# A change to a kernel

A Trainium2 kernel in raw Bass for eight cores. Each change is traced through the code before it is run; then its result is given, and at the end why.

## The inputs

From the reference program:

~~~python
D_MODEL = 1024
BATCH = 4
SEQ = 4096
DEPTH = 1
CHUNK = 64
LEFT_CHUNKS = 8
BAND = (LEFT_CHUNKS + 1) * CHUNK
D_MIX = D_MODEL
D_ATTN = D_MIX // 2
HEAD_DIM = 64
N_HEADS = D_ATTN // HEAD_DIM
D_CONV = D_MIX - D_ATTN
CONV_GROUPS = 8
CONV_WIDTH = 31
MAX_REL = 128
D_FF = 2816
D_IN = 3 * D_ATTN + 2 * D_CONV
EPS = 1e-6
NEG_INF = -1e30
kernel_name = "hymba_conformer_chunk_attn_conv_block"
def setup_inputs(seed: int = 0) -> dict:
    key = jax.random.key(seed)
    ks = jax.random.split(key, 20)
    L = DEPTH
    f32 = jnp.float32
    def normal(k, shape, scale):
        return jax.random.normal(k, shape, f32) * scale
    def gain(k, shape):
        return 1.0 + 0.02 * jax.random.normal(k, shape, f32)
    return {
        "x": jax.random.normal(ks[0], (BATCH, SEQ, D_MODEL), f32),
        "ffn1_norm": gain(ks[1], (L, D_MODEL)),
        "ffn1_gate": normal(ks[2], (L, D_MODEL, D_FF), D_MODEL ** -0.5),
        "ffn1_up": normal(ks[3], (L, D_MODEL, D_FF), D_MODEL ** -0.5),
        "ffn1_down": normal(ks[4], (L, D_FF, D_MODEL), D_FF ** -0.5),
        "mix_norm": gain(ks[5], (L, D_MODEL)),
        "w_in": normal(ks[6], (L, D_MODEL, D_IN), D_MODEL ** -0.5),
        "rel_bias": normal(ks[7], (L, 2 * MAX_REL + 1, N_HEADS), 0.1),
        "dw_kernel": normal(ks[8], (L, CONV_WIDTH, D_CONV), CONV_WIDTH ** -0.5),
        "dw_bias": normal(ks[9], (L, D_CONV), 0.02),
        "conv_ln_g": gain(ks[10], (L, D_CONV)),
        "conv_ln_b": normal(ks[11], (L, D_CONV), 0.02),
        "w_out": normal(ks[12], (L, D_MIX, D_MODEL), D_MIX ** -0.5),
        "ffn2_norm": gain(ks[13], (L, D_MODEL)),
        "ffn2_gate": normal(ks[14], (L, D_MODEL, D_FF), D_MODEL ** -0.5),
        "ffn2_up": normal(ks[15], (L, D_MODEL, D_FF), D_MODEL ** -0.5),
        "ffn2_down": normal(ks[16], (L, D_FF, D_MODEL), D_FF ** -0.5),
        "final_norm": gain(ks[17], (D_MODEL,)),
    }
~~~

## The kernel

This version passes the check below. Parts that the changes do not touch are left out, as marked.

~~~python
import numpy as np
from contextlib import ExitStack
import concourse.bass as bass
import concourse.mybir as mybir
from concourse.bass_utils import run_bass_kernel_spmd
F32 = mybir.dt.float32
BF16 = mybir.dt.bfloat16
AF = mybir.ActivationFunctionType
ALU = mybir.AluOpType
D = 1024
DFF = 2816
EPS = 1e-6
HALF = [(0, 12), (12, 10)]
CS_GAIN = 0
CS_DWB = 32
CS_LNG = 48
CS_LNB = 64
CS_RB = 80
CS_HV = 88
CS_N = 96
CC_S = 0
CC_I = 576
CC_N = 608
FB = [[(0, 1, 2), (1, 2)], [(3, 4), (3, 4)]]
OWN = [(1, 2), (3, 4)]
XS = [0, 1, 2, 0, 1]
HS = [0, 1, 2, 0, 2]
KS = [0, 1, 2, 0, 1]
STEPS = [
# ... lines 30 to 35 left out
FACTOR = [(0, 128, 256), (0, 256, 128), None, (256, 512, 128), (0, 384, 0)]
BEYOND = [(448,), (), (64, 448), (192,), ()]
def blk(b):
    return (b - 1) % 2
# ... lines 40 to 43 left out
    def scores(upto):
        nonlocal nq
        while nq < min(upto, 40):
            out.append(("qk",) + steps[nq])
            nq += 1
    def norm(e):
        b, j, s = steps[e]
        out.append(("nl", b, j))
        out.append(("at", b, j))
# ... lines 53 to 71 left out
def make_plan():
    P = []
    def gu(f, b, pc, f2):
        P.append(("gu", f, b, pc, f2))
        P.append(("gs", f, b, pc, f2))
        P.append(("gm", f, b, pc, f2))
    def sq(w, b, *kcs):
        P.extend(("sq", w, b, k) for k in kcs)
    def st(w, b, *kcs):
        P.extend(("st", w, b, k) for k in kcs)
    def rs(w, b):
        P.append(("rs", w, b))
    def ap(w, b, *kcs):
        P.extend(("ap", w, b, k) for k in kcs)
    def ffn(sb, f):
        bs = FB[sb][f]
        if sb == 0 and f == 0:
            sq(0, 1, 0, 1, 2, 3)
            gu(0, 0, 0, 0)
            st(0, 1, 0, 1, 2, 3)
            sq(0, 1, 4, 5, 6, 7)
            gu(0, 0, 0, 1)
            st(0, 1, 4, 5, 6, 7)
            rs(0, 1)
            ap(0, 1, *range(8))
            for f2 in range(2):
                gu(0, 1, 0, f2)
            for b in (0, 1):
                for f2 in range(2):
                    gu(0, b, 1, f2)
            k = 0
            for b in (0, 1):
                for f2 in range(2):
                    if k < 8:
                        sq(0, 2, k, k + 1, k + 2, k + 3)
                    gu(0, b, 2, f2)
# ... lines 108 to 156 left out
        for hf, (f0, nf) in enumerate(HALF):
# ... lines 158 to 167 left out
    def dn(f, b, hf, dg, dm2):
        P.append(("dn", f, b, hf, dg, dm2))
        P.append(("rr", f, b, hf, dg, dm2))
# ... lines 171 to 187 left out
    def last_down(sb, f, bs):
        nw = 1 if f == 0 else 3
        P.append(("tl",))
        for dm2 in range(2):
            for b in bs:
                dn(f, b, 1, 0, dm2)
        for bi, b in enumerate(bs):
            a = bs[bi - 1] if bi > 0 else None
            for i in range(6):
                if a is not None and i == 0:
                    sq(nw, a, 6, 7)
                sq(nw, b, i)
                dn(f, b, 1, 1 + i // 2, i % 2)
                if a is not None and i == 0:
                    st(nw, a, 6, 7)
                    rs(nw, a)
                st(nw, b, i)
                if a is not None and 1 <= i <= 4:
                    ap(nw, a, 2 * i - 2, 2 * i - 1)
                    if i == 4 and nw == 3:
                        P.append(("so", a))
    def last_norm(w, b):
        sq(w, b, 6, 7)
        st(w, b, 6, 7)
        rs(w, b)
        ap(w, b, *range(8))
        P.append(("so", b))
    def uc(b, c):
        P.extend([("uc", b, c), ("us", b, c), ("um", b, c)])
    def mix(sb):
# ... lines 218 to 305 left out
    def conv(sb, n):
        P.extend([("cv", sb, n), ("ce", sb, n), ("cb", sb, n)])
        if n + 5 < 16:
            P.append(("tb", sb, n + 5))
        if n >= 2:
            P.append(("cx", sb, n - 2))
    P.append(("tl",))
    sq(0, 0, 0)
    for k in range(8):
        if k < 7:
            sq(0, 0, k + 1)
        st(0, 0, k)
    rs(0, 0)
    ap(0, 0, *range(8))
    ffn(0, 0)
    mix(0)
    ffn(0, 1)
    last_norm(3, 2)
    ffn(1, 0)
    mix(1)
    ffn(1, 1)
    last_norm(3, 4)
    return P
PLAN = make_plan()
def sb_of(b):
    return 0 if b < 3 else 1
def build_nc():
    nc = bass.Bass("TRN2", target_bir_lowering=False)
    def din(name, shape):
        return nc.dram_tensor(name, list(shape), F32, kind="ExternalInput").ap()
    xin_d = din("xin", [5, 128, 4096])
# ... lines 337 to 344 left out
    gmv_d = [[nc.dram_tensor("gmv%d%d" % (sb, i), [128, 4, 528], BF16).ap() for i in range(2)] for sb in range(2)]
    cmv_d = [nc.dram_tensor("cmv%d" % sb, [128, 4, 1024], BF16).ap() for sb in range(2)]
    yout_d = nc.dram_tensor("yout", [4, 128, 4096], F32, kind="ExternalOutput").ap()
    with ExitStack() as es:
        def sb_t(name, shape, dt):
            return es.enter_context(nc.sbuf_tensor(name, list(shape), dt))
        def sem(name):
            return es.enter_context(nc.semaphore(name))
        xres = sb_t("xres", [128, 3, 8, 512], F32)
        gur = sb_t("gur", [128, 3, 4096], BF16)
        dr = sb_t("dr", [128, 6144], BF16)
        kT = sb_t("kT", [128, 3, 4, 512], BF16)
        V = sb_t("V", [128, 3, 4, 4, 192], BF16)
# ... lines 358 to 361 left out
        E = sb_t("E", [128, 8, 384], BF16)
        sq = sb_t("sq", [128, 4, 512], BF16)
        rstd = sb_t("rstd", [128, 2, 512], F32)
        cs = sb_t("cs_sb", [128, CS_N], F32)
        onesS = sb_t("onesS", [128, 128], BF16)
        ones5 = sb_t("ones5", [128, 128], BF16)
        hb = sb_t("hb", [128, 3, 8, 512], BF16)
# ... lines 369 to 371 left out
        sp2 = [es.enter_context(nc.psum_tensor("psS%d" % i, [128, 2, 512], F32)) for i in range(2)]
        pso = [es.enter_context(nc.psum_tensor("psO%d" % i, [128, 512], F32)) for i in range(4)]
        ps = [sp2[0][:, 0, :], sp2[0][:, 1, :], sp2[1][:, 0, :], sp2[1][:, 1, :]] + [t[:, :] for t in pso]
        def carve(off, nbytes, dt):
            a = scr[:, off // 4:(off + nbytes) // 4]
            return a if dt is F32 else a.bitcast(dt)
        AT = carve(0, 36864, BF16).rearrange("p (b f t) -> p b f t", b=3, f=12)
# ... lines 379 to 384 left out
        rr = carve(33024, 4096, F32).rearrange("p (i t) -> p i t", i=2)
# ... lines 386 to 388 left out
        mean_sb = tmp[:, 0, 0:256]
        var_sb = tmp[:, 0, 256:512]
        ocp = tmp[:, 1, :]
        s_cs = sem("s_cs")
        s_cc = sem("s_cc")
        s_bias = sem("s_bias")
        s_x = [[sem("s_x%d%s" % (i, p)) for p in "ab"] for i in range(3)]
        s_o = [[sem("s_o%d%s" % (i, p)) for p in "ab"] for i in range(3)]
        s_gu = [sem("s_gu%d" % i) for i in range(3)]
        s_d = [sem("s_d%d" % i) for i in range(3)]
        s_gp = [sem("s_gp%d" % i) for i in range(2)]
        s_gw = [sem("s_gw%d" % i) for i in range(2)]
        s_co = sem("s_co")
        s_cw = sem("s_cw")
        s_f = [sem("s_f%d" % i) for i in range(4)]
        st_mm = sem("st_mm")
        pr_mm = sem("pr_mm")
        dn_mm = sem("dn_mm")
        pj_mm = sem("pj_mm")
        qk_mm = sem("qk_mm")
        pv_mm = sem("pv_mm")
# ... lines 410 to 412 left out
        a_sq = sem("a_sq")
        a_ln = sem("a_ln")
        a_rs = sem("a_rs")
# ... lines 416 to 426 left out
        v_set = sem("v_set")
        v_ap = sem("v_ap")
        v_pr = sem("v_pr")
        v_rr = sem("v_rr")
# ... lines 431 to 441 left out
        v_ls = sem("v_ls")
        v_lx = sem("v_lx")
        v_wr = sem("v_wr")
        N = {}
        count = {}
        for it in PLAN:
            kind = {"uc": "gu", "us": "silu", "gs": "silu", "um": "gm"}.get(it[0], it[0])
            if kind == "wo":
                if 3 in it[3]:
                    N[("wo", it[1], it[2])] = count.get("wo", 0)
                    count["wo"] = count.get("wo", 0) + 1
                continue
            key = it
# ... lines 455 to 462 left out
                kind = "pea" if it[-1] % 2 == 0 else "pev"
                N[key + ("by",)] = kind
            N[key] = count.get(kind, 0)
            count[kind] = count.get(kind, 0) + 1
        def norm_n(w, b):
            return N["rs", w, b]
        def evac(h, key):
            key = ("pe",) + key
            h.wait_ge(a_pj if N[key + ("by",)] == "pea" else v_pj, N[key] + 1)
        GU_LOADS = []
        D_LOADS = []
        GU_FREE = []
        D_FREE = []
# ... lines 476 to 488 left out
        GU_SB = 29
        def gu_at(sb, f, pc):
            return GU_SB * sb + 18 * f + pc
        def gu_wait(h, p):
            h.wait_ge(s_gu[p % 3], 16 * (p // 3 + 1))
        def d_wait(h, p):
            h.wait_ge(s_d[p % 3], 16 * (p // 3 + 1))
        def d_buf(p):
            if p % 3 == 2:
                return gP[:, :, :, :].rearrange("p q c t -> p (q c t)")[:, 0:3072]
            return dr[:, (p % 3) * 3072:(p % 3 + 1) * 3072]
        def values(slot, tt):
            return V[:, slot, tt, :, :].rearrange("p j (x d) -> p j x d", x=3)[:, :, 0:3:2, :]
        def key_tile(b, m):
            return (KS[b - 1], m + 4) if m < 0 else (KS[b], m)
        def pe(h):
            seen = set()
            def first(*key):
                new = key not in seen
                seen.add(key)
                return new
            h.wait_ge(v_set, 1)
            for it in PLAN:
                kind = it[0]
                if kind == "st":
                    w, b, kc = it[1:]
                    i = norm_n(w, b)
                    bank = 6 + i % 2
                    if kc == 0:
                        if w == 2 and b in (1, 3):
                            h.wait_ge(v_wr, N["wr", b, 7] + 1)
                        elif i >= 2:
                            h.wait_ge(a_ln, i - 1)
                    h.wait_ge(a_sq, N["sq", w, b, kc] + 1)
                    h.matmul(ps[bank], lhsT=onesS[:, :], rhs=sq[:, N["sq", w, b, kc] % 4, :], start=(kc == 0),
                             stop=(kc == 7)).then_inc(st_mm, 1)
                elif kind == "gu":
                    f, b, pc, f2 = it[1:]
                    sb = sb_of(b)
                    u = N[it]
                    p = gu_at(sb, f, pc)
                    wv = gur[:, p % 3, :].rearrange("p (u k c) -> p u k c", u=2, k=8)
                    if first("gl", p):
                        gu_wait(h, p)
                    if u >= 2:
                        h.wait_ge(v_pr, u - 1)
                    if f == 1 and b == OWN[sb][0] and pc == 0:
                        h.wait_ge(v_wr, N["wr", OWN[sb][1], 5 + 2 * f2] + 1)
                    new = first("gu", f, b)
                    i = norm_n(0 if f == 0 else 2, b)
                    for half in range(2):
                        for kc in range(8):
                            if new and half == 0:
                                h.wait_ge(v_ap, 8 * i + kc + 1)
                            mm = h.matmul(ps[2 * (u % 2) + half], lhsT=wv[:, half, kc, f2 * 128:(f2 + 1) * 128],
                                          rhs=hb[:, HS[b], kc, :], start=(kc == 0), stop=(kc == 7))
                        mm.then_inc(pr_mm, 1)
                elif kind == "dn":
                    f, b, hf, dg, dm2 = it[1:]
# ... lines 548 to 552 left out
                    if first("dl", p):
                        d_wait(h, p)
                    if first("dn", f, b, hf):
                        h.wait_ge(v_pr, N["gu", f, b, (f0 + nf) // 2 - 1, 1] + 1)
                    if f == 1 and hf == 0 and dg == 0 and dm2 == 0:
                        h.wait_ge(v_oc, N["oc", OWN[sb][1], 3] + 1)
                        h.wait_ge(a_nl, 2 * (N["nl", OWN[sb][1], 3] + 1))
                    if w >= 2:
                        h.wait_ge(v_rr, w - 1)
                    a = FB[sb][f].index(b)
                    for fl in range(nf):
                        mm = h.matmul(ps[4 + w % 2], lhsT=wv[:, fl, dm2 * 128:(dm2 + 1) * 128],
                                      rhs=AT[:, a, fl, :], start=(fl == 0), stop=(fl == nf - 1))
                    mm.then_inc(dn_mm, 1)
                elif kind == "uc":
                    b, c = it[1:]
                    sb = sb_of(b)
                    u = N[it]
                    p = gu_at(sb, 0, 11 + c // 2)
                    wv = gur[:, p % 3, :].rearrange("p (k c) -> p k c", k=8)
                    if first("gl", p):
                        gu_wait(h, p)
                    h.wait_ge(v_pr, u - 1)
                    new = first("uc", b)
                    c0 = 448 if b == 0 else 0
                    for ab in range(2):
                        col = ((c % 2) * 2 + ab) * 128
                        for kc in range(8):
                            if new and ab == 0:
                                h.wait_ge(v_ap, 8 * norm_n(1, b) + kc + 1)
                            mm = h.matmul(ps[2 * (u % 2) + ab][:, 0:512 - c0], lhsT=wv[:, kc, col:col + 128],
                                          rhs=hb[:, HS[b], kc, c0:512], start=(kc == 0), stop=(kc == 7))
                        mm.then_inc(pr_mm, 1)
                elif kind == "pj":
                    b, which, j, bank, part = it[1:]
# ... lines 588 to 674 left out
                elif kind == "wo":
# ... lines 676 to 699 left out
                            rhs = coC[sb][:, :, kc - 4, blk(b) * 128:(blk(b) + 1) * 128].rearrange(
                                "p h (k t) -> p k h t", k=8)
                        mm = h.matmul(ps[bank], lhsT=wv[:, kc, (d % 4) * 128:(d % 4 + 1) * 128], rhs=rhs,
                                      start=(kc == 4), stop=(kc == 3))
                    if kcs[-1] == 3:
                        mm.then_inc(wo_mm, 1)
        PJ_USED = {}
        used = {}
        for it in PLAN:
            if it[0] == "pj" and it[5] == 0:
                PJ_USED[N[it[:4]]] = used.get(it[4])
                used[it[4]] = it[1:4]
        DN_BEFORE = [N["rr", 0, 0, 1, 3, 1] + 1, N["rr", 0, 4, 1, 3, 1] + 1]
        def act(h):
            h.wait_ge(s_cs, 16)
            h.wait_ge(v_set, 1)
            tl = 0
            for it in PLAN:
                kind = it[0]
                if kind == "tl":
                    if tl:
                        h.wait_ge(a_tl, tl)
                    tl += 1
                    h.activation(out=tiny[:, 1:2], in_=tiny[:, 0:1], func=AF.Ln).then_inc(a_tl, 1)
                elif kind == "ts":
                    h.wait_ge(a_tl, tl)
                    tl += 1
                    h.activation(out=tiny[:, 1:2], in_=tiny[:, 0:1], func=AF.Silu).then_inc(a_tl, 1)
                elif kind == "sq":
                    w, b, kc = it[1:]
                    q = N[it]
                    if w == 0:
                        h.wait_ge(s_x[XS[b]][kc // 4], 16 * (sb_of(b) + 1))
                    elif w == 2:
                        h.wait_ge(v_wr, N["wr", b, kc] + 1)
                    else:
                        h.wait_ge(v_rr, N["rr", w // 2, b, 1, kc // 2, kc % 2] + 1)
                    if q >= 4:
                        h.wait_ge(st_mm, q - 3)
                    h.activation(out=sq[:, q % 4, :], in_=xres[:, XS[b], kc, :], func=AF.Square).then_inc(a_sq, 1)
                elif kind == "rs":
                    w, b = it[1:]
                    i = norm_n(w, b)
                    rt = rstd[:, i % 2, :]
                    h.wait_ge(st_mm, N["st", w, b, 7] + 1)
                    if i >= 2:
                        h.wait_ge(v_ap, 8 * (i - 1))
                    h.activation(out=rt, in_=ps[6 + i % 2], func=AF.Ln, bias=EPS).then_inc(a_ln, 1)
                    h.wait_ge(a_ln, i + 1)
                    h.activation(out=rt, in_=rt, func=AF.Exp, scale=-0.5).then_inc(a_rs, 1)
                elif kind == "gs":
                    f, b, pc, f2 = it[1:]
                    u = N[it]
                    h.wait_ge(pr_mm, 2 * u + 1)
                    if u >= 2:
                        h.wait_ge(v_pr, u - 1)
                    h.activation(out=tmp[:, u % 2, :], in_=ps[2 * (u % 2)], func=AF.Silu).then_inc(a_pr, 1)
                elif kind == "us":
                    b, c = it[1:]
# ... lines 759 to 787 left out
                elif kind == "nl":
# ... lines 789 to 794 left out
                    h.wait_ge(a_nl, 2 * (a + 1))
                    h.activation(out=rr[:, a % 2, :], in_=rr[:, a % 2, :], func=AF.Exp, scale=-1.0).then_inc(a_nr, 1)
                elif kind == "lr":
                    sb = it[1]
                    h.wait_ge(v_lm, 4 * (sb + 1))
                    h.activation(out=var_sb, in_=var_sb, func=AF.Ln, bias=EPS).then_inc(a_lv, 1)
                    h.wait_ge(a_lv, sb + 1)
                    h.activation(out=var_sb, in_=var_sb, func=AF.Exp, scale=-0.5).then_inc(a_lr, 1)
                elif kind == "cb":
                    sb, n = it[1:]
                    k = N[it]
                    h.wait_ge(v_ce, k + 1)
                    if k >= 4:
                        h.wait_ge(cx_mm, k - 3)
                    h.copy(out=cb2[:, n % 4, 0, :], in_=acc[sb][:, n, :]).then_inc(a_cb, 1)
                    h.activation(out=cb2[:, n % 4, 1, :], in_=acc[sb][:, n, :], func=AF.Square).then_inc(a_cb, 1)
                elif kind == "lc":
                    sb, c = it[1:]
                    h.wait_ge(v_lx, 4 * sb + c + 1)
                    for q in range(4):
                        n = 4 * c + q
                        h.activation(out=coP[:, q, c, :], in_=acc[sb][:, n, :], func=AF.Silu,
                                     bias=cs[:, CS_LNB + n:CS_LNB + n + 1],
                                     scale=cs[:, CS_LNG + n:CS_LNG + n + 1]).then_inc(a_lc, 1)
        PJ_BANK = {it[1:4]: it[4] for it in PLAN if it[0] == "pj"}
        def dve(h):
            h.memset(V[:, 1:3, :, :, 64:128], 1.0)
            h.memset(ones5[:, :], 0.0)
            h.memset(tiny[:, :], 1.0)
            h.memset(onesS[:, :], 1.0 / 1024).then_inc(v_set, 1)
            h.wait_ge(v_set, 1)
            for p in range(4):
                h.memset(ones5[p * 32:(p + 1) * 32, p * 32:(p + 1) * 32], 1.0 / 512)
            h.wait_ge(s_cs, 16)
            h.tensor_copy(out=V[:, 0, :, :, 64:128].rearrange("p a j d -> p (a j) d"),
                          in_=cs[:, CS_HV:CS_HV + 1].unsqueeze(2).broadcast_to([128, 16, 64]))
            for it in PLAN:
                kind = it[0]
                if kind == "ap":
                    w, b, kc = it[1:]
                    i = norm_n(w, b)
                    if kc == 0:
                        h.wait_ge(a_rs, i + 1)
                    gain = cs[:, CS_GAIN + w * 8 + kc:CS_GAIN + w * 8 + kc + 1]
                    xc = xres[:, XS[b], kc, :]
                    dst = xc if w == 3 else hb[:, HS[b], kc, :]
                    h.scalar_tensor_tensor(out=dst, in0=xc, scalar=gain, in1=rstd[:, i % 2, :],
                                           op0=ALU.mult, op1=ALU.mult).then_inc(v_ap, 1)
                elif kind == "gm":
                    f, b, pc, f2 = it[1:]
                    u = N[it]
                    h.wait_ge(pr_mm, 2 * u + 2)
                    h.wait_ge(a_pr, u + 1)
                    ft = pc * 2 + f2 - (12 if pc >= 6 else 0)
                    h.tensor_tensor(out=AT[:, FB[sb_of(b)][f].index(b), ft, :], in0=ps[2 * (u % 2) + 1],
                                    in1=tmp[:, u % 2, :], op=ALU.mult).then_inc(v_pr, 1)
                elif kind == "rr":
                    f, b, hf, dg, dm2 = it[1:]
                    w = N[it]
                    xo = xres[:, XS[b], dg * 2 + dm2, :]
                    h.wait_ge(dn_mm, w + 1)
                    h.scalar_tensor_tensor(out=xo, in0=ps[4 + w % 2], scalar=0.5, in1=xo,
                                           op0=ALU.mult, op1=ALU.add).then_inc(v_rr, 1)
                elif kind == "um":
                    b, c = it[1:]
                    u = N[it]
                    h.wait_ge(a_pr, u + 1)
                    pa = ps[2 * (u % 2)]
                    if b == 0:
                        h.tensor_tensor(out=g[:, :, c, 0:8],
                                        in0=pa[:, 0:64].rearrange("p (h t) -> p h t", h=4)[:, :, 8:16],
                                        in1=tmp[:, u % 2, 0:64].rearrange("p (h t) -> p h t", h=4)[:, :, 8:16],
                                        op=ALU.mult).then_inc(v_pr, 1)
                    else:
                        t0 = 8 + blk(b) * 128
                        h.tensor_tensor(out=g[:, :, c, t0:t0 + 128].rearrange("p h (k t) -> p k h t", k=8),
                                        in0=pa.rearrange("p (k h t) -> p k h t", k=8, h=4),
                                        in1=tmp[:, u % 2, :].rearrange("p (k h t) -> p k h t", k=8, h=4),
                                        op=ALU.mult).then_inc(v_pr, 1)
                elif kind == "hs":
                    h.wait_ge(v_pr, N["um", 2, 3] + 1)
                    h.tensor_copy(out=gH[:, :, :, :], in_=g[:, :, :, 256:264]).then_inc(v_hs, 1)
                elif kind == "hc":
# ... lines 878 to 972 left out
                elif kind == "lx":
# ... lines 974 to 977 left out
                    h.tensor_tensor(out=a, in0=a, in1=var_sb.unsqueeze(1).broadcast_to([128, 4, 256]),
                                    op=ALU.mult).then_inc(v_lx, 1)
                elif kind == "wr":
                    b, d, bank = it[1:]
                    xo = xres[:, XS[b], d, :]
                    h.wait_ge(wo_mm, N["wo", b, d] + 1)
                    h.tensor_tensor(out=xo, in0=ps[bank], in1=xo, op=ALU.add).then_inc(v_wr, 1)
        def pool(h):
            gi, di = 0, 0
            def gu_load(p):
                if p >= 3:
                    h.wait_ge(*GU_FREE[p - 3])
                if p % GU_SB == 14:
                    h.wait_ge(s_gp[0], 64 * (p // GU_SB + 1))
                if p % GU_SB == 15:
                    h.wait_ge(s_gp[1], 64 * (p // GU_SB + 1))
                h.dma_start(out=gur[:, p % 3, :], in_=GU_LOADS[p]).then_inc(s_gu[p % 3], 16)
            def d_load(p):
                src, cols = D_LOADS[p]
                if p >= 3:
                    h.wait_ge(*D_FREE[p - 3])
                if p in (8, 24):
                    h.wait_ge(cv_mm, 16 * (p // 16 + 1))
                h.dma_start(out=d_buf(p)[:, 0:cols], in_=src).then_inc(s_d[p % 3], 16)
            def gu_loads(n):
                nonlocal gi
                for _ in range(n):
                    if gi < 2 * GU_SB:
                        gu_load(gi)
                        gi += 1
            def d_loads(n):
                nonlocal di
                for _ in range(n):
                    if di < len(D_LOADS):
                        d_load(di)
                        di += 1
            h.wait_ge(s_x[0][0], 16)
            gu_loads(1)
            h.wait_ge(s_x[1][0], 16)
            gu_loads(2)
            h.dma_start(out=cbf[:, :], in_=cc_d).then_inc(s_cc, 16)
            d_loads(3)
            for sb in range(2):
                for f in range(2):
                    gu_loads(2)
                    if sb == 1 and f == 0:
# ... lines 1024 to 1027 left out
                    d_loads(1)
                    if f == 0:
                        gu_loads(5)
                        d_loads(3)
                        gu_loads(2)
        def sp(h):
            def load(b):
                for p in range(2):
                    h.dma_start(out=xres[:, XS[b], 4 * p:4 * p + 4, :].rearrange("p k t -> p (k t)"),
                                in_=xin_d[b, :, 2048 * p:2048 * (p + 1)]).then_inc(s_x[XS[b]][p], 16)
            h.dma_start(out=cs[:, :], in_=cs_d).then_inc(s_cs, 16)
            load(0)
            h.wait_ge(s_gu[0], 16)
            load(1)
            h.wait_ge(s_gu[1], 16)
            load(2)
            h.wait_ge(s_gu[2], 16)
            h.dma_start(out=stage.rearrange("p h t -> p (h t)"), in_=bias_d).then_inc(s_bias, 16)
            for it in PLAN:
                kind = it[0]
                if kind == "mv":
                    sb, i = it[1:]
                    h.wait_ge(v_pr, N["um", OWN[sb][1], 2 * i + 1] + 1)
                    if sb == 0:
                        h.wait_ge(v_pr, N["um", 0, 2 * i + 1] + 1)
                    else:
                        h.wait_ge(v_hs, 2)
# ... lines 1055 to 1063 left out
                elif kind == "co":
                    sb = it[1]
                    h.wait_ge(a_lc, 16 * (sb + 1))
                    h.dma_start(out=cmv_d[sb], in_=coP.rearrange("p q c t -> p q (c t)")).then_inc(s_cw, 16)
                    h.wait_ge(s_cw, 16 * (sb + 1))
                    for q in range(4):
                        h.dma_start(out=coC[sb][q * 32:(q + 1) * 32, :, :, :].rearrange("p h c t -> p h (c t)"),
                                    in_=cmv_d[sb][:, q, :].rearrange("(h m) t -> m h t", h=4)).then_inc(s_co, 16)
                    if sb == 0:
                        load(3)
                elif kind == "so":
                    b = it[1]
                    i = norm_n(3, b)
                    parts = 4 if b == 4 else 2
                    m = 8 // parts
                    for p in range(parts):
                        h.wait_ge(v_ap, 8 * i + m * (p + 1))
                        h.dma_start(out=yout_d[b - 1, :, 512 * m * p:512 * m * (p + 1)],
                                    in_=xres[:, XS[b], m * p:m * (p + 1), :].rearrange("p k t -> p (k t)")
                                    ).then_inc(s_f[p] if b == 4 else s_o[XS[b]][p], 16)
                    if b == 1:
                        for p in range(2):
                            h.wait_ge(s_o[1][p], 16)
                            h.dma_start(out=xres[:, 1, 4 * p:4 * p + 4, :].rearrange("p k t -> p (k t)"),
                                        in_=xin_d[4, :, 2048 * p:2048 * (p + 1)]).then_inc(s_x[1][p], 16)
            for p in range(2):
                h.wait_ge(s_o[0][p], 16)
                h.wait_ge(s_o[1][p], 16)
                h.wait_ge(s_o[2][p], 16)
            for p in range(4):
                h.wait_ge(s_f[p], 16)
        with nc.Block() as block:
            @block.tensor
            def _(h):
                pe(h)
            @block.scalar
            def _(h):
                act(h)
            @block.vector
            def _(h):
                dve(h)
            @block.gpsimd
            def _(h):
                pool(h)
            @block.sync
            def _(h):
                sp(h)
    return nc
def _prep_shared(inp):
# ... lines 1113 to 1118 left out
        gu = np.empty((11, 128, 2, 8, 256), f)
# ... lines 1120 to 1144 left out
    cs = np.zeros((128, CS_N), f)
# ... lines 1146 to 1148 left out
    for off, nm in ((CS_DWB, "dw_bias"), (CS_LNG, "conv_ln_g"), (CS_LNB, "conv_ln_b")):
        v = np.asarray(inp[nm], f)[0].reshape(16, 32).T
        cs[:, off:off + 16] = np.tile(v, (4, 1))
# ... lines 1152 to 1156 left out
    S = np.zeros((4, 32, 16, 36), f)
# ... lines 1158 to 1163 left out
    cc[:, CC_I:CC_I + 32] = np.tile(np.eye(32, dtype=f), (4, 1))
# ... lines 1165 to 1172 left out
    bias = np.empty((128, 8, 2, 128), f)
# ... lines 1174 to 1178 left out
def _place(n):
    t = np.arange(n)
    tok = np.empty(n, np.int64)
    tok[(t // 64) * 64 + (t % 4) * 16 + (t % 64) // 4] = t
    return tok
# ... lines 1184 to 1189 left out
        b, half = c // 2, c % 2
# ... lines 1191 to 1202 left out
        cs = shared["cs"].copy()
# ... lines 1204 to 1207 left out
_NC_CACHE = {}
# ... lines 1209 to 1217 left out
        b, half = c // 2, c % 2
# ... lines 1219 to 1225 left out
~~~

## The check

Each version is built for the chip and then run in the instruction-level simulator with its race detector on. The run must end, and the outputs must be finite and agree with the reference within bounds. A version can fail by a data race, a semaphore race, a deadlock, NaN or inf, wrong values, a read of memory that it has not written, or a refusal by the build. The simulator fills memory that was never written with NaN and refuses most reads of bytes that still belong to an earlier tile.

## Change 1, to the kernel above

~~~diff
--- before.py
+++ after.py
@@ -86,19 +86,20 @@
     def ffn(sb, f):
         bs = FB[sb][f]
         if sb == 0 and f == 0:
+            gu(0, 0, 0, 0)
+            gu(0, 0, 0, 1)
             sq(0, 1, 0, 1, 2, 3)
-            gu(0, 0, 0, 0)
+            gu(0, 0, 1, 0)
             st(0, 1, 0, 1, 2, 3)
             sq(0, 1, 4, 5, 6, 7)
-            gu(0, 0, 0, 1)
+            P.append(("tl",))
+            gu(0, 0, 1, 1)
             st(0, 1, 4, 5, 6, 7)
             rs(0, 1)
             ap(0, 1, *range(8))
-            for f2 in range(2):
-                gu(0, 1, 0, f2)
-            for b in (0, 1):
+            for pc in range(2):
                 for f2 in range(2):
-                    gu(0, b, 1, f2)
+                    gu(0, 1, pc, f2)
             k = 0
             for b in (0, 1):
                 for f2 in range(2):
@@ -193,6 +194,9 @@
                 dn(f, b, 1, 0, dm2)
         for bi, b in enumerate(bs):
             a = bs[bi - 1] if bi > 0 else None
+            if b == 4 and nw == 3:
+                end(a)
+                continue
             for i in range(6):
                 if a is not None and i == 0:
                     sq(nw, a, 6, 7)
@@ -206,6 +210,43 @@
                     ap(nw, a, 2 * i - 2, 2 * i - 1)
                     if i == 4 and nw == 3:
                         P.append(("so", a))
+    def end(a):
+        norm = [(0, i) for i in range(6)] + [(0, 6), (0, 7), (1, 6), (1, 7)] + [(1, i) for i in range(6)]
+        k = 0
+        def stats(n):
+            nonlocal k
+            for t, i in norm[k:k + n]:
+                P.append(("th", t, i))
+                if (t, i) == (0, 7):
+                    P.append(("rt", 0))
+            k += n
+        P.extend([("sq", 3, a, 6), ("sq", 3, a, 7)])
+        for t in range(2):
+            for i in range(6):
+                P.extend([("dh", i, t), ("rh", i, t)])
+                if t == 0 and i == 0:
+                    P.extend([("st", 3, a, 6), ("st", 3, a, 7)])
+                    rs(3, a)
+                if t == 0 and 1 <= i <= 4:
+                    ap(3, a, 2 * i - 2, 2 * i - 1)
+                    if i == 4:
+                        P.append(("so", a))
+                if t == 1 and 2 <= i:
+                    P.extend([("ah", 0, 2 * i - 4), ("ah", 0, 2 * i - 3)])
+                if t == 1 and i == 0:
+                    P.extend([("sh", 1, 6), ("sh", 1, 7)])
+                P.append(("sh", t, i))
+                if t == 0 and i == 5:
+                    P.extend([("sh", 0, 6), ("sh", 0, 7)])
+                if t == 0 and i > 1:
+                    stats(1)
+                if t == 1:
+                    stats((2, 2, 2, 2, 1, 1)[i])
+        P.append(("oh", 0))
+        stats(2)
+        P.append(("rt", 1))
+        P.extend(("ah", 1, k) for k in range(8))
+        P.append(("oh", 1))
     def last_norm(w, b):
         sq(w, b, 6, 7)
         st(w, b, 6, 7)
@@ -310,11 +351,14 @@
         if n >= 2:
             P.append(("cx", sb, n - 2))
     P.append(("tl",))
+    P.append(("wm", 14))
     sq(0, 0, 0)
     for k in range(8):
         if k < 7:
             sq(0, 0, k + 1)
         st(0, 0, k)
+        P.append(("wm", 1))
+    P.append(("wm", 8))
     rs(0, 0)
     ap(0, 0, *range(8))
     ffn(0, 0)
@@ -324,7 +368,6 @@
     ffn(1, 0)
     mix(1)
     ffn(1, 1)
-    last_norm(3, 4)
     return P
 PLAN = make_plan()
 def sb_of(b):
@@ -392,7 +435,8 @@
         s_cs = sem("s_cs")
         s_cc = sem("s_cc")
         s_bias = sem("s_bias")
-        s_x = [[sem("s_x%d%s" % (i, p)) for p in "ab"] for i in range(3)]
+        s_x = [[sem("s_x%d%s" % (i, p)) for p in "abcd"] for i in range(3)]
+        s_g0 = sem("s_g0")
         s_o = [[sem("s_o%d%s" % (i, p)) for p in "ab"] for i in range(3)]
         s_gu = [sem("s_gu%d" % i) for i in range(3)]
         s_d = [sem("s_d%d" % i) for i in range(3)]
@@ -400,7 +444,7 @@
         s_gw = [sem("s_gw%d" % i) for i in range(2)]
         s_co = sem("s_co")
         s_cw = sem("s_cw")
-        s_f = [sem("s_f%d" % i) for i in range(4)]
+        s_f = [sem("s_f%d" % i) for i in range(8)]
         st_mm = sem("st_mm")
         pr_mm = sem("pr_mm")
         dn_mm = sem("dn_mm")
@@ -445,7 +489,8 @@
         N = {}
         count = {}
         for it in PLAN:
-            kind = {"uc": "gu", "us": "silu", "gs": "silu", "um": "gm"}.get(it[0], it[0])
+            kind = {"uc": "gu", "us": "silu", "gs": "silu", "um": "gm",
+                    "dh": "dn", "rh": "rr", "sh": "sq", "th": "st", "rt": "rs"}.get(it[0], it[0])
             if kind == "wo":
                 if 3 in it[3]:
                     N[("wo", it[1], it[2])] = count.get("wo", 0)
@@ -466,6 +511,10 @@
             count[kind] = count.get(kind, 0) + 1
         def norm_n(w, b):
             return N["rs", w, b]
+        def end_chunk(i):
+            return (i + 2) % 8
+        for i in range(6):
+            N["dn", 1, 4, 1, 1 + i // 2, i % 2] = N["dh", i, 1]
         def evac(h, key):
             key = ("pe",) + key
             h.wait_ge(a_pj if N[key + ("by",)] == "pea" else v_pj, N[key] + 1)
@@ -510,7 +559,10 @@
             h.wait_ge(v_set, 1)
             for it in PLAN:
                 kind = it[0]
-                if kind == "st":
+                if kind == "wm":
+                    for _ in range(it[1]):
+                        h.matmul(ps[0], lhsT=onesS[:, :], rhs=V[:, 1, 0:2, :, 64:128], start=True, stop=True)
+                elif kind == "st":
                     w, b, kc = it[1:]
                     i = norm_n(w, b)
                     bank = 6 + i % 2
@@ -528,7 +580,7 @@
                     u = N[it]
                     p = gu_at(sb, f, pc)
                     wv = gur[:, p % 3, :].rearrange("p (u k c) -> p u k c", u=2, k=8)
-                    if first("gl", p):
+                    if p > 0 and first("gl", p):
                         gu_wait(h, p)
                     if u >= 2:
                         h.wait_ge(v_pr, u - 1)
@@ -536,6 +588,21 @@
                         h.wait_ge(v_wr, N["wr", OWN[sb][1], 5 + 2 * f2] + 1)
                     new = first("gu", f, b)
                     i = norm_n(0 if f == 0 else 2, b)
+                    if p == 0 and b == 0:
+                        if f2 == 0:
+                            h.wait_ge(s_g0, 16)
+                            for half in range(2):
+                                if half == 1:
+                                    gu_wait(h, p)
+                                for kc in range(8):
+                                    if half == 0:
+                                        h.wait_ge(v_ap, 8 * i + kc + 1)
+                                    for g2 in range(2):
+                                        mm = h.matmul(ps[2 * g2 + half], lhsT=wv[:, half, kc, g2 * 128:(g2 + 1) * 128],
+                                                      rhs=hb[:, HS[b], kc, :], start=(kc == 0), stop=(kc == 7))
+                                        if kc == 7 and g2 <= half:
+                                            mm.then_inc(pr_mm, 1 + g2 * half)
+                        continue
                     for half in range(2):
                         for kc in range(8):
                             if new and half == 0:
@@ -564,6 +631,27 @@
                         mm = h.matmul(ps[4 + w % 2], lhsT=wv[:, fl, dm2 * 128:(dm2 + 1) * 128],
                                       rhs=AT[:, a, fl, :], start=(fl == 0), stop=(fl == nf - 1))
                     mm.then_inc(dn_mm, 1)
+                elif kind == "dh":
+                    i, t = it[1:]
+                    w = N[it]
+                    f0, nf = HALF[1]
+                    p = 29 + i // 2
+                    wv = d_buf(p)[:, 0:nf * 256].rearrange("p (f c) -> p f c", f=nf)
+                    if first("dl", p):
+                        d_wait(h, p)
+                    h.wait_ge(v_rr, w - 1)
+                    for fl in range(nf):
+                        mm = h.matmul(ps[4 + w % 2][:, 0:256], lhsT=wv[:, fl, (i % 2) * 128:(i % 2 + 1) * 128],
+                                      rhs=AT[:, 1, fl, 256 * t:256 * t + 256], start=(fl == 0), stop=(fl == nf - 1))
+                    mm.then_inc(dn_mm, 1)
+                elif kind == "th":
+                    t, k = it[1:]
+                    i = N["rt", t]
+                    if N[it] == N["th", t, TH0[t]]:
+                        h.wait_ge(a_ln, i - 1)
+                    h.wait_ge(a_sq, N["sh", t, k] + 1)
+                    h.matmul(ps[6 + i % 2][:, 0:256], lhsT=onesS[:, :], rhs=sq[:, N["sh", t, k] % 4, 0:256],
+                             start=(k == TH0[t]), stop=(k == TH1[t])).then_inc(st_mm, 1)
                 elif kind == "uc":
                     b, c = it[1:]
                     sb = sb_of(b)
@@ -703,6 +791,8 @@
                                       start=(kc == 4), stop=(kc == 3))
                     if kcs[-1] == 3:
                         mm.then_inc(wo_mm, 1)
+        TH0 = [0, 6]
+        TH1 = [7, 5]
         PJ_USED = {}
         used = {}
         for it in PLAN:
@@ -711,7 +801,6 @@
                 used[it[4]] = it[1:4]
         DN_BEFORE = [N["rr", 0, 0, 1, 3, 1] + 1, N["rr", 0, 4, 1, 3, 1] + 1]
         def act(h):
-            h.wait_ge(s_cs, 16)
             h.wait_ge(v_set, 1)
             tl = 0
             for it in PLAN:
@@ -729,7 +818,7 @@
                     w, b, kc = it[1:]
                     q = N[it]
                     if w == 0:
-                        h.wait_ge(s_x[XS[b]][kc // 4], 16 * (sb_of(b) + 1))
+                        h.wait_ge(s_x[XS[b]][kc // 2], 16 * (sb_of(b) + 1))
                     elif w == 2:
                         h.wait_ge(v_wr, N["wr", b, kc] + 1)
                     else:
@@ -737,6 +826,25 @@
                     if q >= 4:
                         h.wait_ge(st_mm, q - 3)
                     h.activation(out=sq[:, q % 4, :], in_=xres[:, XS[b], kc, :], func=AF.Square).then_inc(a_sq, 1)
+                elif kind == "sh":
+                    t, k = it[1:]
+                    q = N[it]
+                    if k < 6:
+                        h.wait_ge(v_rr, N["rh", k, t] + 1)
+                    else:
+                        h.wait_ge(v_rr, N["rr", 1, 4, 1, 0, k - 6] + 1)
+                    h.wait_ge(st_mm, q - 3)
+                    h.activation(out=sq[:, q % 4, 0:256], in_=xres[:, XS[4], end_chunk(k), 256 * t:256 * t + 256],
+                                 func=AF.Square).then_inc(a_sq, 1)
+                elif kind == "rt":
+                    t = it[1]
+                    i = N[it]
+                    rt = rstd[:, i % 2, 0:256]
+                    h.wait_ge(st_mm, N["th", t, TH1[t]] + 1)
+                    h.wait_ge(v_ap, 8 * (i - 1))
+                    h.activation(out=rt, in_=ps[6 + i % 2][:, 0:256], func=AF.Ln, bias=EPS).then_inc(a_ln, 1)
+                    h.wait_ge(a_ln, i + 1)
+                    h.activation(out=rt, in_=rt, func=AF.Exp, scale=-0.5).then_inc(a_rs, 1)
                 elif kind == "rs":
                     w, b = it[1:]
                     i = norm_n(w, b)
@@ -810,6 +918,8 @@
                     h.activation(out=cb2[:, n % 4, 1, :], in_=acc[sb][:, n, :], func=AF.Square).then_inc(a_cb, 1)
                 elif kind == "lc":
                     sb, c = it[1:]
+                    if c == 0:
+                        h.wait_ge(s_cs, 16)
                     h.wait_ge(v_lx, 4 * sb + c + 1)
                     for q in range(4):
                         n = 4 * c + q
@@ -818,11 +928,12 @@
                                      scale=cs[:, CS_LNG + n:CS_LNG + n + 1]).then_inc(a_lc, 1)
         PJ_BANK = {it[1:4]: it[4] for it in PLAN if it[0] == "pj"}
         def dve(h):
-            h.memset(V[:, 1:3, :, :, 64:128], 1.0)
-            h.memset(ones5[:, :], 0.0)
             h.memset(tiny[:, :], 1.0)
-            h.memset(onesS[:, :], 1.0 / 1024).then_inc(v_set, 1)
-            h.wait_ge(v_set, 1)
+            h.memset(onesS[:, :], 1.0 / 1024)
+            h.memset(V[:, 1, :, :, 64:128], 1.0).then_inc(v_set, 1)
+            h.memset(V[:, 2, :, :, 64:128], 1.0)
+            h.memset(ones5[:, :], 0.0).then_inc(v_set, 1)
+            h.wait_ge(v_set, 2)
             for p in range(4):
                 h.memset(ones5[p * 32:(p + 1) * 32, p * 32:(p + 1) * 32], 1.0 / 512)
             h.wait_ge(s_cs, 16)
@@ -855,6 +966,21 @@
                     h.wait_ge(dn_mm, w + 1)
                     h.scalar_tensor_tensor(out=xo, in0=ps[4 + w % 2], scalar=0.5, in1=xo,
                                            op0=ALU.mult, op1=ALU.add).then_inc(v_rr, 1)
+                elif kind == "rh":
+                    i, t = it[1:]
+                    w = N[it]
+                    xo = xres[:, XS[4], end_chunk(i), 256 * t:256 * t + 256]
+                    h.wait_ge(dn_mm, w + 1)
+                    h.scalar_tensor_tensor(out=xo, in0=ps[4 + w % 2][:, 0:256], scalar=0.5, in1=xo,
+                                           op0=ALU.mult, op1=ALU.add).then_inc(v_rr, 1)
+                elif kind == "ah":
+                    t, kc = it[1:]
+                    i = N["rt", t]
+                    if kc == 0:
+                        h.wait_ge(a_rs, i + 1)
+                    xc = xres[:, XS[4], kc, 256 * t:256 * t + 256]
+                    h.scalar_tensor_tensor(out=xc, in0=xc, scalar=cs[:, CS_GAIN + 24 + kc:CS_GAIN + 24 + kc + 1],
+                                           in1=rstd[:, i % 2, 0:256], op0=ALU.mult, op1=ALU.mult).then_inc(v_ap, 1)
                 elif kind == "um":
                     b, c = it[1:]
                     u = N[it]
@@ -991,6 +1117,10 @@
                     h.wait_ge(s_gp[0], 64 * (p // GU_SB + 1))
                 if p % GU_SB == 15:
                     h.wait_ge(s_gp[1], 64 * (p // GU_SB + 1))
+                if p == 0:
+                    h.dma_start(out=gur[:, 0, 0:2048], in_=GU_LOADS[0][:, 0:2048]).then_inc(s_g0, 16)
+                    h.dma_start(out=gur[:, 0, 2048:4096], in_=GU_LOADS[0][:, 2048:4096]).then_inc(s_gu[0], 16)
+                    return
                 h.dma_start(out=gur[:, p % 3, :], in_=GU_LOADS[p]).then_inc(s_gu[p % 3], 16)
             def d_load(p):
                 src, cols = D_LOADS[p]
@@ -1011,10 +1141,10 @@
                     if di < len(D_LOADS):
                         d_load(di)
                         di += 1
-            h.wait_ge(s_x[0][0], 16)
+            h.wait_ge(s_x[0][1], 16)
+            gu_loads(2)
+            h.wait_ge(s_x[1][2], 16)
             gu_loads(1)
-            h.wait_ge(s_x[1][0], 16)
-            gu_loads(2)
             h.dma_start(out=cbf[:, :], in_=cc_d).then_inc(s_cc, 16)
             d_loads(3)
             for sb in range(2):
@@ -1031,16 +1161,17 @@
                         d_loads(3)
                         gu_loads(2)
         def sp(h):
-            def load(b):
-                for p in range(2):
-                    h.dma_start(out=xres[:, XS[b], 4 * p:4 * p + 4, :].rearrange("p k t -> p (k t)"),
-                                in_=xin_d[b, :, 2048 * p:2048 * (p + 1)]).then_inc(s_x[XS[b]][p], 16)
+            def load(b, *parts):
+                for p in parts:
+                    h.dma_start(out=xres[:, XS[b], 2 * p:2 * p + 2, :].rearrange("p k t -> p (k t)"),
+                                in_=xin_d[b, :, 1024 * p:1024 * (p + 1)]).then_inc(s_x[XS[b]][p], 16)
+            load(0, 0, 1, 2, 3)
             h.dma_start(out=cs[:, :], in_=cs_d).then_inc(s_cs, 16)
-            load(0)
             h.wait_ge(s_gu[0], 16)
-            load(1)
+            load(1, 0, 1, 2, 3)
             h.wait_ge(s_gu[1], 16)
-            load(2)
+            h.wait_ge(s_x[1][3], 16)
+            load(2, 0, 1, 2, 3)
             h.wait_ge(s_gu[2], 16)
             h.dma_start(out=stage.rearrange("p h t -> p (h t)"), in_=bias_d).then_inc(s_bias, 16)
             for it in PLAN:
@@ -1070,27 +1201,32 @@
                         h.dma_start(out=coC[sb][q * 32:(q + 1) * 32, :, :, :].rearrange("p h c t -> p h (c t)"),
                                     in_=cmv_d[sb][:, q, :].rearrange("(h m) t -> m h t", h=4)).then_inc(s_co, 16)
                     if sb == 0:
-                        load(3)
+                        load(3, 0, 1, 2, 3)
                 elif kind == "so":
                     b = it[1]
                     i = norm_n(3, b)
-                    parts = 4 if b == 4 else 2
-                    m = 8 // parts
-                    for p in range(parts):
-                        h.wait_ge(v_ap, 8 * i + m * (p + 1))
-                        h.dma_start(out=yout_d[b - 1, :, 512 * m * p:512 * m * (p + 1)],
-                                    in_=xres[:, XS[b], m * p:m * (p + 1), :].rearrange("p k t -> p (k t)")
-                                    ).then_inc(s_f[p] if b == 4 else s_o[XS[b]][p], 16)
+                    for p in range(2):
+                        h.wait_ge(v_ap, 8 * i + 4 * (p + 1))
+                        h.dma_start(out=yout_d[b - 1, :, 2048 * p:2048 * (p + 1)],
+                                    in_=xres[:, XS[b], 4 * p:4 * (p + 1), :].rearrange("p k t -> p (k t)")
+                                    ).then_inc(s_o[XS[b]][p], 16)
                     if b == 1:
                         for p in range(2):
                             h.wait_ge(s_o[1][p], 16)
-                            h.dma_start(out=xres[:, 1, 4 * p:4 * p + 4, :].rearrange("p k t -> p (k t)"),
-                                        in_=xin_d[4, :, 2048 * p:2048 * (p + 1)]).then_inc(s_x[1][p], 16)
+                            load(4, 2 * p, 2 * p + 1)
+                elif kind == "oh":
+                    t = it[1]
+                    for p in range(4):
+                        h.wait_ge(v_ap, 8 * N["rt", t] + 2 * (p + 1))
+                        h.dma_start(out=yout_d[3, :, 1024 * p:1024 * (p + 1)].rearrange(
+                                        "p (k t) -> p k t", k=2)[:, :, 256 * t:256 * t + 256],
+                                    in_=xres[:, XS[4], 2 * p:2 * (p + 1), 256 * t:256 * t + 256]
+                                    ).then_inc(s_f[4 * t + p], 16)
             for p in range(2):
                 h.wait_ge(s_o[0][p], 16)
                 h.wait_ge(s_o[1][p], 16)
                 h.wait_ge(s_o[2][p], 16)
-            for p in range(4):
+            for p in range(8):
                 h.wait_ge(s_f[p], 16)
         with nc.Block() as block:
             @block.tensor
~~~

### Trace

1. Hunks in order.
   - First `ffn`: the order becomes block 0 with pc 0 and 1, then block 1 with pc 0 and 1, with an extra `tl`.
   - `last_down` hands block 4 to `end`, which emits `dh/rh/sh/th/rt/ah/oh` on 256-column halves.
   - `wm` matmuls write bank 0.
   - `s_x` grows to four parts per slot, `s_g0` is new, and `s_f` grows to 8.
   - `N` gets aliases, and `N["dn",1,4,1,..]` is patched.
   - The PE side gets `wm`, a merged `gu` for p=0, `dh` and `th`.
   - On ACT the `s_cs` wait moves to `lc`, and `sh` and `rt` are new.
   - On DVE the memsets are reordered, and `rh` and `ah` are new.
   - Pool splits load 0. SP loads quarters and gains `oh`.

2. `wm` operands. `rhs=V[:, 1, 0:2, :, 64:128]` is 2*4*64 = 512 columns, one bank of `ps[0]`. A multi-dimensional rhs against a flat bank also occurs in `wo` ("p k h t"). Who writes those bytes? `h.memset(V[:, 1, :, :, 64:128], 1.0).then_inc(v_set, 1)`, with `onesS` and `tiny` before it on DVE. The Trainium skill's PSUM page calls VectorE's queue strict FIFO, and PE and ACT wait `v_set` 1. V's middle columns are never rewritten in printed code (`values` takes `0:3:2`). Nothing reads bank 0 before the `gu` matmuls restart it on the same engine, so `wm` is harmless.

3. `v_set` now reaches 2. The diagonal `ones5` memsets follow `wait_ge(v_set, 2)`, so they follow the zero fill. Could a reader of `V[:,2]` or `ones5` pass on `v_set` 1 too early? `ones5`'s diagonal and `V[:,0]` were already written after that signal. DVE writes all of these before its first `ap`, and attention and conv come on PE after `v_ap` waits. The order holds through `v_ap`.

4. ACT without its early `s_cs` wait. Printed ACT uses of `cs` are in `lc`, which has the new wait. Lines 759-787 and 789-794 are left out and may read `cs` (perhaps `CS_RB`). Any work there that follows a matmul on normalised data is ordered: DVE waits `s_cs`, does `ap`, raises `v_ap`; PE waits it and signals ACT. The early ACT kinds (`tl`, `sq`, `rs`, `gs`) read no `cs`.

5. Merged `gu`, p=0, b=0. The units are u=0 and u=1, in banks 0,1 and 2,3.
   - half 0: at kc=7, g2=0 adds 1 (`pr_mm`=1); g2=1 adds none.
   - half 1: g2=0 adds 1 (2); g2=1 adds `1 + g2 * half` = 2 (4).
   - `gs` u=0 waits 1, `gm` u=0 waits 2, `gs` u=1 waits 3, `gm` u=1 waits 4.
   
   At 2, bank 1 is finished; at 4, banks 2 and 3 are. When ACT reads bank 0, PE is in banks 1 to 3, and when DVE reads bank 1 PE has only bank 3 left before u=2. Unit 2 waits `v_pr` 1 before reusing banks 0 and 1, and adds its first increment as 5, which `gs` expects. The four accumulation groups are in four separate banks, so interleaving does not clear another group's bits. An increment of 2 on a matmul is the odd item: the Trainium skill's overview says compute semaphores go by 1, without a stated refusal of 2. It remains a small risk.

6. Loads of p=0. Columns 0:2048 are u=0 of "(u k c)", i.e. half 0, guarded by `s_g0`; the rest by `s_gu[0]` 16. Block 1 reuses p=0 with no wait, but PE has already passed both. Next load into slot 0 is p=3 behind `GU_FREE[0]`; its computation is left out. The last user of pc 0 and of pc 1 is still block 2, f2=1, as before, so a free point named by that unit still covers every read.

7. Startup cycle test. SP: load 0, cs, wait `s_gu[0]`, load 1, wait `s_gu[1]` and `s_x[1][3]`, load 2. Pool: wait `s_x[0][1]`, p=0 and p=1, wait `s_x[1][2]`, p=2. Each wait is fed by an earlier issue on the other queue. Plan: u=2 and 3 need p=1, present. `sq(0,1,4)` is q=12, waiting `st_mm` 9, given by `st(0,1,0)` after u=2, which needs only `v_pr` 1. No loop is formed.

8. Quarter loads. `kc // 2` picks 0..3, each covering two chunks of 512, matching `1024 * p`. Block 4: part p of `s_o[1]` covers chunks 4p..4p+3, reloaded as quarters 2p and 2p+1; `sq` waits 32. Block 3 goes to slot 0, likewise 32.

9. `end`, ring of squares. Is the `sh` order the `th` order? `sh`: (0,0..5),(0,6),(0,7),(1,6),(1,7),(1,0..5); `norm` lists the same. Counts: 4 in t=0, then 2+2+2+2+1+1, then 2, sixteen in all. So `wait_ge(st_mm, q - 3)` truly frees slot q%4.

10. Cycle test there.
    - First: `sh(0,7)` needs `th(0,3)`, which on PE follows `dh(5,0)` and needs only `sh(0,3)`.
    - Middle: `sh(1,0)` needs `th(0,6)`; on PE it follows `dh(1,1)`, waiting `rh(5,0)`. `rt(0)` comes after `sh(1,1)`, which needs `rh(1,1)`; on DVE the first `ah` comes after `rh(2,1)`, so it does not hold that up. `sh(1,2)` needs `th(1,6)`, which follows `dh(2,1)` waiting `rh(0,1)`.
    - Last: `sh(1,5)` needs `th(1,1)`, emitted at i=3.
    
    All advance.

11. Banks and statistics. With `rs(3,3)` = n, `rt` 0 = n+1 and `rt` 1 = n+2. `th(1,6)` rewrites the bank of n and waits `a_ln` n+1, so that Ln is done. `th(0,0)` waits n. `rt` 1 reuses `rstd` slot n%2 after `v_ap` 8(n+1), all of block 3's `ap`. Starts k=0 and 6, stops k=7 and 5, match the order. `TH0` is assigned before the block calls `pe`. `dh` bank 4+w%2 waits `v_rr` w-1, covering w-2.

12. Data. `end_chunk(i)` = i+2 equals `dg*2+dm2` for dg=1+i//2; k=6,7 map to chunks 0,1, whose `rr` precedes. Weights p=29,30,31 occupy slots 2,0,1 and stay for t=1, provided `D_LOADS` ends at 32 (left out); the patched `N["dn",...]` names the t=1 use in case a later load asks. `AT` index 1 is block 4. `ah` rewrites only its half, after `a_rs`, hence after all squares of that half.

13. Output. `oh` waits `8 * N["rt", t] + 2 * (p + 1)`; `ah` counts follow block 3's eight. Columns 256t of two chunks are sent while DVE touches the other half. Eight `s_f` are waited on; slots 0, 1, 2 of `s_o` are fed by blocks 3, 1, 2.

14. Weighing. No printed line yields a fault. The riskiest new access is the reuse of statistics banks by `th(1,6)` after `rs(3,3)`, closed by `h.wait_ge(a_ln, i - 1)`. What remains is the increment of 2 and the left-out `GU_FREE`/`D_LOADS` lines. The forecast is that it passes.

Verdict before the run: it passes the check (chance of passing: 87 in 100).

### Result

The version passed the check. It also gave the right result on a Trainium2 chip.

## Why change 1 passed

A near version failed with a data race:

~~~text
RaceCondition: Single-core race (core 0)
WRITE(sq) without proper synchronization with prior op READ(sq) which is PE instruction #6857, but this WRITE is only synchronized with PE instructions through #6845.
Prior Instruction I-8086 :  PE Matmult out=[dt.float32@psO2_set:[[512, 128], [1, 256]]] in=[dt.bfloat16@sq_set:[[2048, 128], [1, 256]], dt.bfloat16@onesS_set:[[128, 128], [1, 128]]] start_tensor_calc=False stop_tensor_calc=False tile_size=(128, 128) tile_position=(0, 0)  update:S[st_mm]++1
[cut]
~~~

From that version to this one:

~~~diff
--- before.py
+++ after.py
@@ -234,9 +234,9 @@
                 if t == 1 and 2 <= i:
                     P.extend([("ah", 0, 2 * i - 4), ("ah", 0, 2 * i - 3)])
+                if t == 1 and i == 0:
+                    P.extend([("sh", 1, 6), ("sh", 1, 7)])
                 P.append(("sh", t, i))
                 if t == 0 and i == 5:
                     P.extend([("sh", 0, 6), ("sh", 0, 7)])
-                if t == 1 and i == 0:
-                    P.extend([("sh", 1, 6), ("sh", 1, 7)])
                 if t == 0 and i > 1:
                     stats(1)
@@ -581,7 +581,5 @@
                     p = gu_at(sb, f, pc)
                     wv = gur[:, p % 3, :].rearrange("p (u k c) -> p u k c", u=2, k=8)
-                    if p == 0 and f2 == 0 and b == 0:
-                        h.wait_ge(s_g0, 16)
-                    elif first("gl", p):
+                    if p > 0 and first("gl", p):
                         gu_wait(h, p)
                     if u >= 2:
@@ -591,7 +589,20 @@
                     new = first("gu", f, b)
                     i = norm_n(0 if f == 0 else 2, b)
+                    if p == 0 and b == 0:
+                        if f2 == 0:
+                            h.wait_ge(s_g0, 16)
+                            for half in range(2):
+                                if half == 1:
+                                    gu_wait(h, p)
+                                for kc in range(8):
+                                    if half == 0:
+                                        h.wait_ge(v_ap, 8 * i + kc + 1)
+                                    for g2 in range(2):
+                                        mm = h.matmul(ps[2 * g2 + half], lhsT=wv[:, half, kc, g2 * 128:(g2 + 1) * 128],
+                                                      rhs=hb[:, HS[b], kc, :], start=(kc == 0), stop=(kc == 7))
+                                        if kc == 7 and g2 <= half:
+                                            mm.then_inc(pr_mm, 1 + g2 * half)
+                        continue
                     for half in range(2):
-                        if half == 1 and p == 0 and f2 == 0 and b == 0:
-                            gu_wait(h, p)
                         for kc in range(8):
                             if new and half == 0:
~~~

The easiest thing to break was the four-slot ring `sq[:, q % 4, ...]`. A writer waits `h.wait_ge(st_mm, q - 3)`, which counts statistics matmuls rather than naming one, so it protects a slot only if squares are made in the order in which `th` reads them. The deciding rule is in the code: `norm` reads (1,6), (1,7), then (1,0), and this version emits `("sh", 1, 6), ("sh", 1, 7)` before `("sh", t, i)`.

The near version emitted (1,0) first. Let B be the index of (0,0). There `sh(1,0)` was B+8 but its reader `th(1,0)` stayed at B+10. `sh(1,2)`, B+12, takes the same slot and waits `st_mm` B+9, which covers only `th(1,6)`, index B+8.

The message agrees. From `th(1,6)` to `th(1,0)` lie `th(1,7)` and the ten matmuls of `dh(3,1)`, so the distance is 12: #6845 to #6857. The read is 256 columns wide, has start and stop False, and updates `st_mm`, as `th(1,0)` does. The writer is cut off the message; it is likely `sh(1,2)`. That race on a chip: not run.

The merged `gu` increments 1, 1 and 2 sum to the 4 that `gm` of unit 1 awaits.

The trace in hindsight. Step 9 decided it: it compared the order of `sh` with `norm` and counted 4+10+2 = 16, which makes `q - 3` mean the right reader. Step 10's targets recount correctly: `sh(1,0)` to `th(0,6)`, `sh(1,2)` to `th(1,6)`, `sh(1,5)` to `th(1,1)`.

One sentence of step 7 is false, without effect on its conclusion: not every wait there is fed from the other queue, since SP's wait on `s_x[1][3]` is fed by `load(1, 0, 1, 2, 3)`, which SP itself issued earlier. 

Step 14 ranked the statistics banks as riskiest; the near version failed at the ring instead, already closed in step 9. The pass settles two open doubts for this kernel: the increment of 2, and step 4's unseen ACT readers of `cs` after the moved wait. Steps 4, 6 and 12 rested partly on left-out lines (759-787, `GU_FREE`, `D_LOADS`).

To carry over. When a change adds producers to a ring whose slots are freed by a counting wait such as `st_mm >= q - 3`, list the order of writes and the order of reads side by side and check that they match entry by entry.
